# A change to a kernel

A Trainium2 kernel in Tile. Each change is traced through the code before it is run; then its result is given, and at the end why.

## The inputs

From the reference program:

~~~python
D_MODEL = 1024
BATCH = 1
SEQ = 4096
DEPTH = 1
N_META = 16
GRID_W = 64
HEAD_DIM = 64
N_Q_HEADS = 8
N_KV_HEADS = 2
GQA_GROUP = N_Q_HEADS // N_KV_HEADS
ATTN_WIDTH = N_Q_HEADS * HEAD_DIM
KV_WIDTH = N_KV_HEADS * HEAD_DIM
FOURIER_GROUPS = 8
FOURIER_GROUP_DIM = 64
FOURIER_WIDTH = FOURIER_GROUPS * FOURIER_GROUP_DIM
MIX_WIDTH = FOURIER_WIDTH + ATTN_WIDTH
IN_WIDTH = 2 * FOURIER_WIDTH + ATTN_WIDTH + 2 * KV_WIDTH + ATTN_WIDTH
SPLIT_POINTS = (FOURIER_WIDTH, 2 * FOURIER_WIDTH, 2 * FOURIER_WIDTH + ATTN_WIDTH,
                2 * FOURIER_WIDTH + ATTN_WIDTH + KV_WIDTH,
                2 * FOURIER_WIDTH + ATTN_WIDTH + 2 * KV_WIDTH)
Q_BLOCK = 128
ROPE_THETA = 10000.0
AXIS_ROT_DIM = HEAD_DIM // 2
AXIS_N_FREQ = AXIS_ROT_DIM // 2
EPS = 1e-6
kernel_name = "hymba_fnet_axial_gqa_encoder"
_drawn_inputs = setup_inputs
def setup_inputs(seed: int = 0) -> dict:
    key = jax.random.key(seed)
    ks = jax.random.split(key, 10)
    f32 = jnp.float32
    x = jax.random.normal(ks[0], (BATCH, SEQ, D_MODEL), f32)
    meta_tokens = jax.random.normal(ks[1], (N_META, D_MODEL), f32)
    norm_g = 1.0 + 0.05 * jax.random.normal(ks[2], (DEPTH, D_MODEL), f32)
    w_in = jax.random.normal(ks[3], (DEPTH, D_MODEL, IN_WIDTH), f32) * D_MODEL ** -0.5
    w_fmix = jax.random.normal(ks[4], (DEPTH, FOURIER_GROUPS, FOURIER_GROUP_DIM, FOURIER_GROUP_DIM), f32) * FOURIER_GROUP_DIM ** -0.5
    b_fmix = 0.02 * jax.random.normal(ks[5], (DEPTH, FOURIER_GROUPS, FOURIER_GROUP_DIM), f32)
    q_norm_g = 1.0 + 0.05 * jax.random.normal(ks[6], (DEPTH, HEAD_DIM), f32)
    k_norm_g = 1.0 + 0.05 * jax.random.normal(ks[7], (DEPTH, HEAD_DIM), f32)
    w_out = jax.random.normal(ks[8], (DEPTH, MIX_WIDTH, D_MODEL), f32) * MIX_WIDTH ** -0.5
    final_g = 1.0 + 0.05 * jax.random.normal(ks[9], (D_MODEL,), f32)
    return {"x": x, "meta_tokens": meta_tokens, "norm_g": norm_g, "w_in": w_in,
            "w_fmix": w_fmix, "b_fmix": b_fmix, "q_norm_g": q_norm_g, "k_norm_g": k_norm_g,
            "w_out": w_out, "final_g": final_g}
def setup_inputs(seed=0):
    import zlib
    import numpy as np
    out = dict(_drawn_inputs(seed))
    spreads = {}
    factors = {'meta_tokens': 3.13, 'norm_g': 2.687, 'b_fmix': 6.819, 'q_norm_g': 8.0, 'k_norm_g': 8.0}
    for name, (base, spread) in spreads.items():
        noise = np.random.default_rng([zlib.crc32(name.encode()), seed]).standard_normal(out[name].shape)
        drawn = base * np.exp(spread * noise) if base else spread * noise
        out[name] = __import__('jax').numpy.asarray(drawn.astype(out[name].dtype))
    for name, factor in factors.items():
        out[name] = (out[name] * factor).astype(out[name].dtype)
    return out
~~~

## The kernel

This version passes the check below. Parts that the changes do not touch are left out, as marked.

~~~python
from contextlib import ExitStack
import numpy as np
import concourse.bass as bass
import concourse.tile as tile
from concourse import mybir
from concourse.masks import make_identity
F32 = mybir.dt.float32
F16 = mybir.dt.float16
BF16 = mybir.dt.bfloat16
I32 = mybir.dt.int32
AF = mybir.ActivationFunctionType
ALU = mybir.AluOpType
AX = mybir.AxisListType
PSUM = bass.MemoryType.PSUM
DRAM = bass.MemoryType.DRAM
P = 128
D = 1024
ND = 8
# ... lines 19 to 21 left out
NT = 32
HD = 64
NH = 8
NC_, NS_ = 264, 248
# ... lines 26 to 29 left out
WS = 64.0
# ... lines 31 to 35 left out
def emit(tc, a):
    nc = tc.nc
    V, S, T, G = nc.vector, nc.scalar, nc.tensor, nc.gpsimd
    dma = nc.sync.dma_start
    top = ExitStack()
    with top:
        top.enter_context(tc.manual_schedule())
        def pool(st, name, bufs=1, space=None):
            kw = {} if space is None else {"space": space}
            return st.enter_context(tc.tile_pool(name=name, bufs=bufs, **kw))
        dr = pool(top, "dr", 1, DRAM)
        q_d = dr.tile([NT, P, NH, P], F16, name="q_d")
# ... lines 48 to 65 left out
        sh1, sh2 = pool(top, "sh1"), pool(top, "sh2", 2)
# ... lines 67 to 80 left out
        kk = []
        def k_load(runs):
            if not kk:
                kk.append(sh1.tile([P, NT + 1, 2, P], F16, tag="k", name="K0"))
# ... lines 85 to 88 left out
        ld = dict(kk=kk, k_load=k_load, sh1=sh1, sh2=sh2, acs=acs, acs_load=acs_load, cts=cts, ct_load=ct_load)
        phase_a(tc, a, pool, mm3, id16, id32, dict(
            q_d=q_d, k_d=k_d, v_d=v_d, fg_d=fg_d, ag_d=ag_d, r_d=r_d, acs_d=acs_d, ge_d=ge_d, wo_d=wo_d, ld=ld))
        phase_b(tc, a, pool, mm3, id32, id16, dict(
            q_d=q_d, k_d=k_d, v_d=v_d, fg_d=fg_d, ag_d=ag_d, mf_d=mf_d, wo_d=wo_d, ld=ld))
def phase_a(tc, a, pool, mm3, id16, id32, sc):
    nc = tc.nc
    V, S, T, G = nc.vector, nc.scalar, nc.tensor, nc.gpsimd
    dma, adma = nc.sync.dma_start, nc.scalar.dma_start
    q_d, k_d, v_d, fg_d, ag_d, r_d, acs_d, ge_d, wo_d, ld = (
        sc[n] for n in ("q_d", "k_d", "v_d", "fg_d", "ag_d", "r_d", "acs_d", "ge_d", "wo_d", "ld"))
    order = [NT, 0, 31, 15, 16, 14]
# ... lines 101 to 103 left out
        groups.append([t for t in dict.fromkeys(need) if t not in order])
# ... lines 105 to 107 left out
    with ExitStack() as st:
        wp = pool(st, "wa")
        w1 = pool(st, "a1", 1)
        w2 = pool(st, "a2", 2)
        sm = pool(st, "as", 3)
        pp = pool(st, "pp", 4, PSUM)
        pt = pool(st, "pt", 2, PSUM)
        pf = pool(st, "pf", 2, PSUM)
        wh = wp.tile([P, ND, NW], F16, name="wh")
        wl = wp.tile([P, ND, NW], F16, name="wl")
        wcs = ld["sh1"].tile([P, 2, ND, 512], F16, tag="w", name="wcs")
# ... lines 119 to 137 left out
        room = ld["sh1"].tile([P, 4, D], F32, tag="k", name="room")
# ... lines 139 to 163 left out
        def stat_store(ts):
            c0, m = pos[ts[0]], len(ts)
            ps = pt.tile([P, 512], F32, tag="pt", name="pr")
# ... lines 167 to 179 left out
        def weff(c, hf):
            wt = wts[c]
            ps = pf.tile([P, 512], F32, tag="pf", name="pw")
# ... lines 183 to 222 left out
        def xsplit(t):
# ... lines 224 to 226 left out
            S.activation(xh[:, :, :n], xt[:, :, :n], AF.Copy)
            G.tensor_tensor(out=xl[:, :, :n], in0=xt[:, :, :n], in1=xh[:, :, :n], op=ALU.subtract)
            tab = w2.tile([P, 2, 2, HD], F32, tag="tab", name="tab")
            G.tensor_tensor(out=tab[:n], in0=gt[:n], in1=cs[:n].unsqueeze(1).broadcast_to([n, 2, 2, HD]),
                            op=ALU.mult)
            xs[t] = [n, xh, xl, tab]
        def proj(t, c0, c1):
            n, xh, xl, _ = xs[t]
            ps = pp.tile([P, 512], F32, tag="pp", name="ps")
            o = ps[:n, :c1 - c0]
            for d in range(ND):
                T.matmul(o, xh[:, d, :n], wh[:, d, c0:c1], start=d == 0, stop=False)
                T.matmul(o, xh[:, d, :n], wl[:, d, c0:c1], start=False, stop=False)
                if c0:
                    T.matmul(o, xl[:, d, :n], wh[:, d, c0:c1], start=False, stop=d == ND - 1)
            for d in range(ND if c0 else 0, ND):
                T.matmul(o, xl[:, d, :n], wh[:, d, c0:c1], start=False, stop=d == ND - 1)
            return o
        live = {}
        def rot(t, src, lo, hi, w):
            n, m, tab, z = xs[t][0], hi - lo, xs[t][3], live[t]
            lo, hi = lo - z["o"], hi - z["o"]
            V.tensor_tensor(out=z["t1"][:n, lo:hi], in0=src,
                            in1=tab[:n, w, 0].unsqueeze(1).broadcast_to([n, m, HD]), op=ALU.mult)
            V.tensor_tensor(out=z["t2"][:n, lo:hi].rearrange("p h (i two)->p h i two", two=2),
                            in0=src.rearrange("p h (i two)->p h i two", two=2)[:, :, :, ::-1],
                            in1=tab[:n, w, 1].rearrange("p (i two)->p i two", two=2).unsqueeze(1)
                            .broadcast_to([n, m, HD // 2, 2]), op=ALU.mult)
        def tile_kv(t):
# ... lines 256 to 264 left out
            S.activation(z["sq"][:n, 8 - o:10 - o], kp, AF.Square, scale=rt)
            vs = w2.tile([P, 2, HD], F32, tag="vs", name="vs")
            S.activation(vs[:n], kvp[:, P:].rearrange("p (h c)->p h c", c=HD), AF.Copy, scale=rt)
            vst = vsb[pos[t] % 3]
            S.activation(vst[:n, :, 0:64], vs[:n], AF.Copy)
            G.tensor_tensor(out=vst[:n, :, 65:129], in0=vs[:n], in1=vst[:n, :, 0:64], op=ALU.subtract)
            store(v_d[t, :n], vst[:n])
            rot(t, kp, 8, 10, 1)
        def tile_q(t):
            n = xs[t][0]
            qp = proj(t, 256, 768).rearrange("p (h c)->p h c", c=HD)
            S.activation(live[t]["sq"][:n, 0:8], qp, AF.Square, scale=rw[:n, pos[t]:pos[t] + 1])
            rot(t, qp, 0, 8, 0)
        def tile_norm(t):
            n, z = xs[t][0], live[t]
            h0 = 0 if t < NT else 8
            ssq = sm.tile([P, 10], F32, tag="ssq", name="ssq")
            rq = sm.tile([P, 10], F32, tag="rq", name="rq")
            t1, t2 = z["t1"][:n], z["t2"][:n]
            G.tensor_tensor(out=t1, in0=t1, in1=t2, op=ALU.add)
            V.tensor_reduce(ssq[:n, h0:], z["sq"][:n], axis=AX.X, op=ALU.add)
            V.tensor_scalar(out=ssq[:n, h0:], in0=ssq[:n, h0:], scalar1=1.0 / HD, scalar2=EPS,
                            op0=ALU.mult, op1=ALU.add)
# ... lines 288 to 290 left out
            G.tensor_tensor(out=t1, in0=t1, in1=rq[:n, h0:].unsqueeze(2).broadcast_to([n, 10 - h0, HD]),
                            op=ALU.mult)
        def tile_gate(t, c0, dst):
            ps = proj(t, c0, c0 + 512)
            go = w2.tile([P, 512], F32, tag=f"g{c0}", name=f"g{c0}")
            S.activation(go, ps, AF.Silu, scale=rw[:, pos[t]:pos[t] + 1])
            adma(dst[t * P:(t + 1) * P], go)
        def tile_stack(t):
            n, qn, ks = xs[t][0], live[t]["t1"], ksb[pos[t] % 2]
            kn = qn[:n, 8 - live[t]["o"]:]
            if t < NT:
                qs = live[t]["qs"] = w2.tile([P, NH, 2, HD], F16, tag="qs", name="qs")
                S.activation(qs[:, :, 0], qn[:, 0:8], AF.Copy)
                V.tensor_tensor(out=qs[:, :, 1], in0=qn[:, 0:8], in1=qs[:, :, 0], op=ALU.subtract)
            S.activation(ks[:n, :, 0, 0], kn, AF.Copy)
            S.activation(ks[:n, :, 0, 1], kn, AF.Copy)
            V.tensor_tensor(out=ks[:n, :, 1, 0], in0=kn, in1=ks[:n, :, 0, 0], op=ALU.subtract)
        def tile_tr(t):
            n, ks = xs.pop(t)[0], ksb[pos[t] % 2]
            z = live.pop(t)
            kt = pt.tile([P, 8, P], F16, tag="pt", name="kt")
            for i in range(4):
                T.transpose(kt[:, i, :n], ks[:n, i // 2, i % 2].rearrange("p a b->p (a b)"), id16[:n, :n])
# ... lines 314 to 316 left out
            if t < NT:
                qt = pt.tile([P, 8, P], F16, tag="pt", name="qt")
                for h in range(NH):
                    T.transpose(qt[:, (h % 2) * 4 + h // 2], z["qs"][:, h].rearrange("p a b->p (a b)"), id16)
                qo = w2.tile([P, NH, P], F16, tag="qo", name="qo")
                S.activation(qo, qt, AF.Copy)
                adma(q_d[t], qo)
        fst = {}
        def first(i):
            return i * P + (0 if i < 4 else 5) if i < 8 else 4 * P
        def fold_load(i, k):
            n = P if i < 8 else NTAIL
            if k == 0:
                fst["rb", i] = w1.tile([P, 4, P], F32, tag="rb", name="rb")
            if k == 0 or i == 0:
                b = first(i)
                for s, o in enumerate((b, L - b - n + 1, HALF + b, HALF - b - n + 1)):
                    if i or s // 2 == k:
                        dma(fst["rb", i][:, s, :n], r_d[0:1, o:o + n].broadcast_to([P, n]))
            sg = ld["sh2"].tile([P, 2, ND, P], F32, tag="c", name="sg")
            dma(sg[:, :, :, :n], a["fx"][i, k] if i < 8 else a["ft"][k])
            fst["sg", i, k] = sg
        def fold_scale(i, k, e):
            n = P if i < 8 else NTAIL
            sg = fst["sg", i, k]
            rr = fst["rb", i][:, 2 * k + e, :n]
            if e == (0 if 4 <= i < 8 else 1):
                rr = rr[:, ::-1]
            G.tensor_tensor(out=sg[:, e, :, :n], in0=sg[:, e, :, :n],
                            in1=rr.unsqueeze(1).broadcast_to([P, ND, n]), op=ALU.mult)
        def fold_add(i, k):
            n = P if i < 8 else NTAIL
            sg = fst["sg", i, k]
            p = w1.tile([P, ND, P], F32, tag="pq", name="pq")
            V.tensor_tensor(out=p[:, :, :n], in0=sg[:, 0, :, :n], in1=sg[:, 1, :, :n], op=ALU.add)
            V.tensor_tensor(out=sg[:, 0, :, :n], in0=sg[:, 0, :, :n], in1=sg[:, 1, :, :n], op=ALU.subtract)
            fst["pd", i, k] = (p, sg[:, 0])
        def fold_hi(i, k, x):
            h = w2.tile([P, ND, P], F16, tag=f"fh{x}", name=f"fh{x}")
            fst["h", i, k, x] = h
            S.activation(h, fst["pd", i, k][x], AF.Copy)
        def fold_lo(i, k, x):
            l = w2.tile([P, ND, P], F16, tag=f"fl{x}", name=f"fl{x}")
            fst["l", i, k, x] = l
            (V if x else G).tensor_tensor(out=l, in0=fst["pd", i, k][x], in1=fst["h", i, k, x], op=ALU.subtract)
        def even_load(i):
            fst["ge", i] = w1.tile([P, 512], F32, tag="ge", name="ge")
            dma(fst["ge", i], ge_d[7 - i])
        def fproj(i, k, x):
            w, nn = (wsn, NS_) if x else (wc, NC_)
            h, l = fst.pop(("h", i, k, x)), fst.pop(("l", i, k, x))
            m = P if i < 8 else 32 + NTAIL
            ps = pf.tile([P, 512], F32, tag="pf", name="pf")
            o = ps[:m, :nn]
            for d in range(ND):
                mm3(o, h[:, d, :m], l[:, d, :m], w[0][:, d], w[1][:, d], d == 0, d == ND - 1)
            cs = slice(NC_, 512) if x else slice(0, NC_)
            if i == 8:
                for odd in range(2):
                    o = ps[32 * odd:32 * odd + NTAIL, :nn]
                    tl = w1.tile([P, NC_], F16, tag="tl", name="tl")[:, :nn]
                    th = w1.tile([P, NC_], F16, tag="th", name="th")[:, :nn]
                    lt = w1.tile([P, NC_], F16, tag="lt", name="lt")[:, :nn]
                    V.memset(tl, 0.0)
                    S.activation(th[0:NTAIL], o, AF.Copy, scale=1.0 / WS)
                    V.scalar_tensor_tensor(out=lt[0:NTAIL], in0=o, scalar=1.0 / WS, in1=th[0:NTAIL],
                                           op0=ALU.mult, op1=ALU.subtract)
                    V.tensor_copy(tl[0:NTAIL], th[0:NTAIL])
                    V.tensor_copy(tl[32:32 + NTAIL], lt[0:NTAIL])
                    V.tensor_copy(tl[64:64 + NTAIL], th[0:NTAIL])
                    dma(acs_d[odd, :, 8, 0, cs], tl)
            elif k == 0:
                f = w1.tile([P, NC_], F32, tag=f"f0{x}", name=f"f0{x}")[:, :nn]
                S.activation(f, o, AF.Copy, scale=1.0 / WS)
                fst["f", i, x] = f
            else:
                f = fst.pop(("f", i, x))
                def put(g, ty, j):
                    hl = w2.tile([P, 2, NC_], F16, tag="ahl", name="ahl")[:, :, :nn]
                    S.activation(hl[:, 0], g, AF.Copy)
                    G.tensor_tensor(out=hl[:, 1], in0=g, in1=hl[:, 0], op=ALU.subtract)
                    dma(acs_d[ty, :, j, :, cs], hl)
                g = w1.tile([P, NC_], F32, tag="fe1", name="fe1")[:, :nn]
                V.scalar_tensor_tensor(out=g, in0=o, scalar=-1.0 / WS, in1=f, op0=ALU.mult, op1=ALU.add)
                put(g, 1, i)
                g = w1.tile([P, NC_], F32, tag="fe0", name="fe0")[:, :nn]
                V.scalar_tensor_tensor(out=g, in0=o, scalar=1.0 / WS, in1=f, op0=ALU.mult, op1=ALU.add)
                if i < 4:
                    dma(ge_d[i, :, cs], g)
                else:
                    ge = fst["ge", i][:, cs]
                    h = w1.tile([P, NC_], F32, tag="fe1", name="fe1")[:, :nn]
                    V.tensor_tensor(out=h, in0=ge, in1=g, op=ALU.add)
                    put(h, 0, 7 - i + 4 * x)
                    V.tensor_tensor(out=g, in0=ge, in1=g, op=ALU.subtract)
                    put(g, 0, 7 - i + 4 * (1 - x))
        def tail():
            pd = []
            for k in range(2):
                fold_scale(8, k, 0)
# ... lines 417 to 423 stand in the diff
            for x in range(2):
                f = w1.tile([P, ND, P], F32, tag="pq", name="pq")
                V.memset(f, 0.0)
                for c0, op in ((64, ALU.add), (32, ALU.subtract)):
                    V.tensor_tensor(out=f[:, :, c0:c0 + NTAIL], in0=pd[0][:, x, :, :NTAIL],
                                    in1=pd[1][:, x, :, :NTAIL], op=op)
                mir = f[:, :, 67:69][:, :, ::-1]
                V.tensor_tensor(out=f[:, :, 0:2], in0=f[:, :, 64:66], in1=mir, op=ALU.add)
                V.tensor_copy(f[:, :, 2:3], f[:, :, 66:67])
                V.tensor_tensor(out=f[:, :, 3:5], in0=f[:, :, 64:66], in1=mir, op=ALU.subtract)
                fst["pd", 8, 0] = (f, f)
# ... lines 435 to 437 left out
        def fix_load():
            fix["wst"] = w1.tile([P, ND, P], F32, tag="pq", name="wst").rearrange("p (e g) c -> p e g c", e=2)
            fix["sgn"] = wp.tile([P, 2], F32, name="sgn")
            dma(fix["wst"], a["wst"])
            dma(fix["sgn"], a["sgn"])
        def fix_prep():
            wst, sgn = fix["wst"], fix["sgn"]
            wv = w2.tile([P, ND, P], F32, tag="xt", name="wv").rearrange("p (e g) c -> p e g c", e=2)
            wvh, wvl = (ld["sh1"].tile([P, 2, 4, P], F16, tag=t, name=n) for t, n in (("mh", "wvh"), ("ml", "wvl")))
            V.scalar_tensor_tensor(out=wv[:, 0], in0=wst[:, 0], scalar=sgn[:, 0:1], in1=wst[:, 1],
                                   op0=ALU.mult, op1=ALU.add)
            V.scalar_tensor_tensor(out=wv[:, 1], in0=wst[:, 1], scalar=sgn[:, 0:1], in1=wst[:, 0],
                                   op0=ALU.mult, op1=ALU.add)
            S.activation(wvh, wv, AF.Copy, scale=WS)
            V.scalar_tensor_tensor(out=wvl, in0=wv, scalar=WS, in1=wvh, op0=ALU.mult, op1=ALU.subtract)
            ld["wv"] = (wvh, wvl)
        def wo_load(d):
            dma(room[:, d % 2], a["wo"][d * P:(d + 1) * P])
        def wo_split(d):
            wt, hl = room[:, d % 2], room[:, 2 + d % 2].bitcast(F16).rearrange("p (w c) -> p w c", w=2)
            S.activation(hl[:, 0], wt, AF.Copy, scale=WS)
            V.scalar_tensor_tensor(out=hl[:, 1], in0=wt, scalar=WS, in1=hl[:, 0], op0=ALU.mult, op1=ALU.subtract)
# ... lines 460 to 463 left out
        def at(slot, f, *args):
            plan.setdefault(slot, []).append((f, args))
        for c, hf in [(c, hf) for c in range(4) for hf in range(2)]:
            at(c * 2 + hf, weff, c, hf)
        for i in range(8):
            b = i * PER + 2
            if i < 7:
                ts = groups[i + 1]
                ss = sm.tile([P, len(ts)], F32, tag=f"ss{len(ts)}", name="ss", bufs=1)
                for c, t in enumerate(ts):
                    d = 2 * c if i == 0 else c
# ... lines 475 to 481 stand in the diff
                at(b + 8, even_load, i)
            for k in range(2):
                o = b + 6 * k
                at(o, fold_scale, i, k, 0)
                at(o + 1, fold_scale, i, k, 1)
                at(o + 2, fold_add, i, k)
                at(o + 3, fold_hi, i, k, 0)
                at(o + 4, fold_lo, i, k, 0)
                at(o + 4, fold_hi, i, k, 1)
                at(o + 5, fold_lo, i, k, 1)
                at(o + 9, fproj, i, k, 0)
                at(o + 12, fproj, i, k, 1)
        for d in range(10):
            if d > 1:
                at(7 * PER + 2 + d, wo_split, d - 2)
            if d < 8:
                at(7 * PER + 2 + d, wo_load, d)
        b = 8 * PER + 3
        at(b, tail)
        at(b + 3, fproj, 8, 0, 0)
        at(b + 4, fproj, 8, 0, 1)
        at(b + 5, ld["ct_load"], 0)
        at(b + 5, ld["ct_load"], 1)
        at(b + 8, ld["acs_load"], 0)
        at(b + 9, fix_load)
        at(b + 14, fix_prep)
        done = 27
        def runs(ts):
            out = [(t, t + 1) for t in ts if t == NT]
            for t in sorted(ts):
                if t < NT:
                    if out and out[-1][1] == t:
                        out[-1] = (out[-1][0], t + 1)
                    else:
# ... lines 516 to 522 stand in the diff
        dma(g64, a["g"])
        V.tensor_scalar(out=g64, in0=g64, scalar1=WS, scalar2=None, op0=ALU.mult)
        for t in vsb:
            G.memset(t, 1.0)
        for t in ksb:
            G.memset(t, 0.0)
            G.memset(t[:, :, 1, 1, 0:8], 256.0)
        ss0 = wp.tile([P, 6], F32, name="ss0")
        G.memset(ss0, float(D))
        KV, QC, GA, GB = (0, 256), (256, 768), (768, 1280), (1280, 1792)
        warm = sm.tile([P, 6], F32, tag="warm", name="warm")
        S.activation(warm, ss0, AF.Copy)
# ... lines 535 to 555 left out
        stat_end(order[:3], ss0[:, 0:3])
# ... lines 557 to 593 left out
        stat_store(order[:3])
# ... lines 595 to 598 left out
        for d_, s_ in late:
            dma(d_, s_)
        late[:] = [None]
        dma(dch, a["dch"])
        for c, t in enumerate((15, 16, 14)):
            stat(t, ss0, 3 + c)
            weff_load(c)
        stat_end(order[3:6], ss0[:, 3:6])
# ... lines 607 to 610 left out
        plan[0][:0] = [(stat_store, (order[3:6],)), (fold_load, (0, 1))]
        slot = 0
        for j in range(3, NT + 1):
            t = order[j]
            if j + 2 <= NT:
                xload(order[j + 2])
            if j < NT:
                xsplit(order[j + 1])
# ... lines 619 to 624 left out
            tile_tr(order[j - 1])
# ... lines 626 to 630 left out
        tile_tr(order[-1])
        for s in sorted(plan):
            deal(s)
def phase_b(tc, a, pool, mm3, id32, id16, sc):
    nc = tc.nc
    V, S, T, G = nc.vector, nc.scalar, nc.tensor, nc.gpsimd
    dma = nc.sync.dma_start
    q_d, k_d, v_d, fg_d, ag_d, mf_d, wo_d, ld = (
        sc[n] for n in ("q_d", "k_d", "v_d", "fg_d", "ag_d", "mf_d", "wo_d", "ld"))
    LAG = 5
    with ExitStack() as st:
        bp = pool(st, "bp")
        w1 = pool(st, "b1", 1)
        w2 = pool(st, "b2", 2)
        wk = pool(st, "bw", LAG + 3)
        sm = pool(st, "bs", 2)
        pm = pool(st, "pm", 2, PSUM)
# ... lines 648 to 650 left out
        K = [ld["kk"][0], bp.tile([P, NT + 1, 2, P], F16, name="K1")]
# ... lines 652 to 656 left out
        G.memset(K[1][:, NT, :, NMETA:], 0.0)
        G.memset(VV[:, NT], 0.0)
        for t in qB:
            G.memset(t[64:P], 0.0)
        for t in nm:
            G.memset(t, 0.0)
        pairs = [(b, p) for b in range(NQB) for p in range(4)]
        def qload(b, part=(0, 1)):
            src = q_d[4 * b:4 * b + 4].rearrange("t p h c->p t h c")
# ... lines 666 to 671 left out
        def k1_load():
            dma(K[1][:, NT, :, :NMETA], k_d[NT, :, 2:4, :NMETA])
            for i in range(2):
                s = slice(16 * i, 16 * i + 16)
                dma(K[1][:, s], k_d[s, :, 2:4].rearrange("t p a c->p t a c"))
        def v_load(i):
            if i == 3:
                dma(VV[:NMETA, NT], v_d[NT, :NMETA])
            s = slice(8 * i, 8 * i + 8)
# ... lines 681 to 687 left out
        wvh, wvl = ld["wv"]
        bias, stk8 = (w2.tile([P, 512], F32, tag="mf", name=n) for n in ("bias", "stk8"))
        stk = w1.tile([P, 4, P], F32, tag="hh", name="stk")
        thl = w1.tile([P, 2, 2, 4, P], F16, tag="yo", name="thl")
        mos = w2.tile([P, 4, 512], F32, tag="ob", name="mo")
        fgs = {}
        stk8 = stk8.rearrange("p (g c)->p g c", c=P)
        def fix_load():
            dma(bias, a["bias"])
            V.memset(stk8[0:64], 0.0)
# ... lines 698 to 702 left out
        def dft_units(i, spare):
            u, odd = seq[i], int(i > 8)
            if i == 0 or unit[i] != unit[i - 1]:
                fcur["ct"] = ld["cts"].pop(0)
            ct, src = fcur["ct"], ld["acs"][odd]
            mms = []
            ps = []
# ... lines 710 to 713 left out
            def one(x, slot, chunk, w, first, last):
                if not ps:
                    ps.append((pv if spare else pp).tile([P, 512], F32, tag="o" if spare else "po", name="pd"))
                cs = slice(0, NC_) if x == 0 else slice(NC_, 512)
                r = ps[0][:, cs]
                if chunk == 8:
                    T.matmul(r, ct[0:96, x, slot], src[0:96, 8, 0, cs], start=False, stop=last,
                             skip_group_check=True)
                else:
                    T.matmul(r, ct[:, x, slot + (w == 2)], src[:, chunk, int(w == 1), cs],
                             start=first, stop=False, skip_group_check=True)
            for x in range(2):
                row = []
                for s0, c0, n, st in parts:
                    row += [(x, s0 + 2 * c, c0 + c, w) for c in range(n) for w in range(3)] + [(x, st, 8, 0)]
                mms += [z + (k == 0, k == len(row) - 1) for k, z in enumerate(row)]
            def gather():
                rows = slice(32 * odd, 32 * odd + 4) if u is LAST else slice(0, P)
                sk = stk8 if u is LAST else stk
                c = ps[0][:4 if u is LAST else P]
                S.activation(sk[rows, :, 0:64], c[:, 0:256].rearrange("p (g c)->p g c", g=4), AF.Copy, scale=FNORM)
                hi = sk[rows, :, 64:].rearrange("p g (e c)->p g e c", e=2)
                S.activation(hi[:, :, :, 0], c[:, 256:264].rearrange("p (g e)->p g e", e=2), AF.Copy, scale=FNORM)
# ... lines 737 to 749 stand in the diff
                ps = pq.tile([P, 512], F32, tag="s", name="s").rearrange("p (g c)->p g c", c=P)
            else:
                ps = pm.tile([P, 2, 512], F32, tag="m", name="m")[:, 0].rearrange("p (g c)->p g c", c=P)
            for g in range(4):
                T.transpose(ps[:, g, :n], sk[:n, g], id32[:n, :n])
# ... lines 755 to 767 stand in the diff
                if ver == 0:
                    skip = max(0, (NMETA - k0 + st - 1) // st)
                    return [(skip, P - skip, k0 + st * skip - NMETA, st)]
                return [(0, P, L - k0 - st * (P - 1) - NMETA, st)]
            if ver == 0:
                return [(0, 4, 2 * 1025 - NMETA, 2), (32, 4, 2 * 1024 + 1 - NMETA, 2)]
            return [(61, 3, L - 2 * 1027 - NMETA, 2), (28, 4, L - 2055 - NMETA, 2)]
        def rows(d, t0, n, st):
            return d[t0:t0 + st * (n - 1) + 1:st]
        def fg_load(u):
# ... lines 778 to 780 left out
            elif seq[u][0] < NMETA:
                V.memset(fgu[0:32, 0], 0.0)
            for ver in range(2):
                for p0, n, t0, st in runs_of(u, ver):
                    dma(fgu[p0:p0 + n, ver], rows(fg_d, t0, n, st))
        def mix(u, early):
            n = 64 if seq[u] is LAST else P
            mo = mos[:, 2 * (u % 2):2 * (u % 2) + 2]
            if early:
                t = [pq.tile([P, 512], F32, tag="s", name="s") for _ in range(2)]
            else:
                t = pm.tile([P, 2, 512], F32, tag="m", name="m")
                t = [t[:, i] for i in range(2)]
            for ver in range(2):
                for g in range(4):
# ... lines 796 to 809 stand in the diff
                    held.append((rows(mf_d, t0, m, st), mo[p0:p0 + m, ver]))
        flist = []
        SPARE = 8
        fcur = {}
        def f_fill():
            done = []
            for i, u in enumerate(seq):
                flist.append(("begin", i))
                flist.extend([("d", None)] * (50 if i > 8 else 52 if u is LAST else 26))
# ... lines 819 to 825 stand in the diff
                flist.insert(min(pos_ + (8 if i < 8 else 13), end), ("t", (trans, i)))
        f_fill()
        def f_step(n, heavy, early=False):
            while flist:
                k, arg = flist[0]
                if k == "begin":
                    mms, gather = dft_units(arg, arg % 2 == 0 and arg < SPARE)
                    fcur.update(mms=mms, gather=gather, i=arg)
                    if arg != 8:
                        fg_load(arg)
                elif k == "d":
                    if n == 0:
                        return
                    n -= 1
                    fcur["mms"].pop(0)()
                elif k == "gap":
                    flist.pop(0)
                    return
                elif k == "gather":
                    fcur["gather"]()
                    if arg + 1 < len(seq) and unit[arg] != unit[arg + 1] and unit[arg] + 2 < 14:
                        ld["ct_load"](unit[arg] + 2)
                    release()
                    if arg == 8:
                        ld["acs_load"](1)
                    flist.pop(0)
                    if not early:
                        return
                    continue
                else:
                    if not heavy:
                        return
                    heavy -= 1
                    f, u = arg
                    f(u, early)
                flist.pop(0)
        woh, wol = [], []
        def wo_load():
            woh.append(ld["sh1"].tile([P, ND, D], F16, tag="w", name="woh"))
            wol.extend(ld["sh2"].tile([P, 4, D], F16, tag="c", name="wol") for _ in range(2))
            for d in range(0, ND, 2):
                dma(woh[0][:, d:d + 2], wo_d[0, :, d:d + 2])
                dma(wol[d // 4][:, d % 4:d % 4 + 2], wo_d[1, :, d:d + 2])
        met, rowt = {}, []
# ... lines 870 to 876 stand in the diff
                    rs = slice(64 * e, 64 * e + 64)
                    T.matmul(t[:, e], q[rs, s, p], K[kv][rs, 4 * c:4 * c + 4, 0], start=True, stop=True)
                V.tensor_reduce(mx[:, s, :, c], t, axis=AX.X, op=ALU.max)
            def meta():
                ps = range(4) if b else range(p, p + 2)
                if p == 0:
                    met[b] = sm.tile([P, 2, 4, 4], F32, tag="met", name="met")
                t = pm.tile([P, 2, 512], F32, tag="m", name="m")
                for x in ps:
                    for e in range(2):
                        rs = slice(64 * e, 64 * e + 64)
                        for s in range(4):
                            o = 64 * x + 16 * s
                            T.matmul(t[:, e, o:o + 16], q[rs, s, x], K[x // 2][rs, NT, 0, :NMETA],
                                     start=x == ps[0] and s == 0, stop=True, skip_group_check=x > ps[0] or s > 0)
# ... lines 892 to 898 stand in the diff
                V.scalar_tensor_tensor(out=n[:, 64:72].rearrange("p (e s)->p e s", s=4),
                                       in0=m.rearrange("p s e->p e s"), scalar=-1.0 / 256.0,
                                       in1=met[b][:, :, p], op0=ALU.mult, op1=ALU.min)
            def fin():
                t = pm.tile([P, 2, 512], F32, tag="m", name="m")
                T.matmul(t[:, 0, :P], n, id16, start=True, stop=True)
                rowt.append(t)
            def put():
                t = rowt.pop()
                V.tensor_tensor(
                    out=qB[b % 2].rearrange("p s (e q) c->p e s q c", e=2)[64:72, :, :, p],
# ... lines 910 to 916 stand in the diff
        def stream(i):
            b, p = pairs[i]
            kv = p // 2
            if p == 0:
                obs[b] = w2.tile([P, 4, 512], F32, tag="ob", name="ob")
            ob = obs[b]
            out = []
            for e in range(2):
                h = 2 * p + e
                qa, qb = qA[b % 2][:, :, 4 * e + p], qB[b % 2][:, :, 4 * e + p]
                acc = []
                for t in range(NT + 1):
                    out.append(step(h, kv, t, qa, qb, acc, ob, gts[i][:, :, e * HD:(e + 1) * HD]))
            return out
        def step(h, kv, t, qa, qb, acc, ob, gate):
            d = {}
            def qk(eng):
                s = pq.tile([P, 512], F32, tag="s", name="s")
                T.matmul(s, K[kv][:, t, 0], qa, start=True, stop=False)
                T.matmul(s, K[kv][:, t, 1], qb, start=False, stop=True)
                pe = wk.tile([P, 512], F32, tag="pe", name="pe")
                rr = wk.tile([P, 512], F16, tag="rr", name="rr")
                S.activation(pe, s, AF.Exp, scale=HD ** -0.5)
                hi = pe.bitcast(BF16)[:, 1::2]
                eng.tensor_tensor(out=rr, in0=pe, in1=hi, op=ALU.subtract)
                d["hi"], d["rr"] = hi, rr
            def pvm():
                if t == 0:
                    acc.append(pv.tile([P, 512], F32, tag="o", name="o"))
# ... lines 946 to 948 left out
                for s in range(4):
                    cs = slice(s * P, (s + 1) * P)
                    c0 = s * 129
                    if s < 3:
                        T.matmul(o[:, c0:c0 + 129], hi[:, cs], va, start=t == 0 and s == 0, stop=t == NT,
                                 skip_group_check=True)
                    else:
                        T.matmul(o[:, c0:c0 + 65], hi[:, cs], vh, start=False, stop=t == NT,
                                 skip_group_check=True)
                        T.matmul(o[:, c0:c0 + 64], hi[:, cs], vl, start=False, stop=t == NT,
                                 skip_group_check=True)
                    T.matmul(o[:, c0:c0 + 65], rr[:, cs], vh, start=False, stop=t == NT, skip_group_check=True)
                if t == NT:
                    tt = w2.tile([P, 452], F32, tag="tt", name="tt")
                    rc = sm.tile([P, 4], F32, tag="rc", name="rc")
                    S.activation(tt, o[:, :452], AF.Copy)
# ... lines 965 to 967 left out
                    G.tensor_tensor(out=dst[:, 0:3], in0=tv[:, :, 0:64], in1=tv[:, :, 65:129], op=ALU.add)
                    G.tensor_tensor(out=dst[:, 0:3], in0=dst[:, 0:3], in1=gate[:, 0:3], op=ALU.mult)
                    G.tensor_tensor(out=dst[:, 3], in0=tt[:, 387:451], in1=gate[:, 3], op=ALU.mult)
                    G.tensor_tensor(out=dst, in0=dst, in1=rc.unsqueeze(2).broadcast_to([P, 4, HD]), op=ALU.mult)
# ... lines 972 to 983 left out
        def out_tr(b, s):
            mf, xr = pst[b, s]
            t = pm.tile([P, 2, 512], F32, tag="m", name="m")
            tv = t.rearrange("p a (b c)->p (a b) c", c=P)
            for j in range(8):
                src = mf[:, j * P:(j + 1) * P] if j < 4 else obs[b][:, s, (j - 4) * P:(j - 3) * P]
                T.transpose(tv[:, j], src, id32)
            mh = ld["sh1"].tile([P, 8, P], F16, tag="mh", name="mh")
            ml = ld["sh1"].tile([P, 8, P], F16, tag="ml", name="ml")
            S.activation(mh, tv, AF.Copy)
            pst[b, s] = [mh, ml, xr]
            return lambda: V.tensor_tensor(out=ml, in0=tv, in1=mh, op=ALU.subtract)
        def out_units(b, s):
            d = {}
            def one(k, j):
# ... lines 999 to 1001 left out
                cs = slice(k * 512, (k + 1) * 512)
                i, w = j // 3, j % 3
                T.matmul(d["po"], (ml if w == 2 else mh)[:, i],
                         wol[i // 4][:, i % 4, cs] if w == 1 else woh[0][:, i, cs], start=j == 0, stop=j == 23)
                if j == 23:
                    if k == 0:
                        d["hh"] = w1.tile([P, D], F32, tag="hh", name="hh")
                    V.scalar_tensor_tensor(out=d["hh"][:, cs], in0=d["po"], scalar=1.0 / WS, in1=xr[:, cs],
                                           op0=ALU.mult, op1=ALU.add)
            return [[(lambda k=k, j=j: one(k, j)) for j in range(24)] for k in range(2)], d
        def out_end(b, s, d):
            xr, hh = pst.pop((b, s))[-1], d["hh"]
            ss = sm.tile([P, 1], F32, tag="ss", name="ss")
            rf = sm.tile([P, 1], F32, tag="rf", name="rf")
            def square():
                S.activation(xr, hh, AF.Square, accum_out=ss)
            t = sm.tile([P, 1], F32, tag="r1t", name="r1t")
            h = sm.tile([P, 1], F32, tag="r1h", name="r1h")
            def guess():
                V.tensor_scalar(out=ss, in0=ss, scalar1=1.0 / D, scalar2=EPS, op0=ALU.mult, op1=ALU.add)
# ... lines 1022 to 1024 left out
            def scale():
                yo = w1.tile([P, D], F32, tag="yo", name="yo")
# ... lines 1027 to 1029 left out
            return square, guess, newton, newton, newton, scale
        def root0(y, x, t, h):
            V.tensor_scalar(out=t.bitcast(I32), in0=x.bitcast(I32), scalar1=1, scalar2=None,
                            op0=ALU.logical_shift_right)
            V.tensor_scalar(out=y.bitcast(I32), in0=t.bitcast(I32), scalar1=-1, scalar2=0x5F3759DF,
                            op0=ALU.mult, op1=ALU.add)
            V.tensor_scalar(out=h, in0=x, scalar1=-0.5, scalar2=None, op0=ALU.mult)
        def root1(y, t, h):
            V.tensor_scalar(out=t, in0=y, scalar1=y, scalar2=h, op0=ALU.mult, op1=ALU.mult)
            V.tensor_scalar(out=y, in0=t, scalar1=1.5, scalar2=y, op0=ALU.add, op1=ALU.mult)
        AT = [0, 5, 9, 15, 19, 23, 26, 30, 34, 38, 42, 45, 49, 52, 55, 58]
        MT, TR, O0, O1 = 60, 12, 15, 39
# ... lines 1042 to 1071 stand in the diff
        assert fcur["i"] >= SPARE
        def block0(g, mid):
            if g < 3:
# ... lines 1075 to 1083 stand in the diff
                dma(fgb[0], a["fgb"])
                wo_load()
                release()
        pend = []
        prev = None
        for i, (b, p) in enumerate(pairs):
            if p == 1 and b + 1 < NQB:
                qload(b + 1)
            if i > 4:
                out_load(b - 1, p)
            elif i == 4:
                load_mf(0, 0)
            gs, last = [], {}
            if i + 1 < len(pairs):
                gs, meta, red, fin, put = max_units(i + 1)
# ... lines 1099 to 1105 left out
            for j, (qk, pvm) in enumerate(stream(i)):
                qk(V if j in on_dve else G)
# ... lines 1108 to 1115 left out
                for f in gs[:n]:
                    f()
                gs = gs[n:]
# ... lines 1119 to 1136 left out
                pend.append(pvm)
                if len(pend) > LAG:
                    pend.pop(0)()
        b = NQB - 1
        hv, lv = (t[(b + 1) % 2].rearrange("p a h c->p (a h) c") for t in (qA, qB))
        def tail_tr(s, part):
            src = pst[b, s][0] if part == 0 else obs[b][:, s]
            t = pq.tile([P, 512], F32, tag="s", name="s")
            for j in range(4):
                T.transpose(t[:, j * P:(j + 1) * P], src[:, j * P:(j + 1) * P], id32)
            x = slice(4 * (2 * s + part), 4 * (2 * s + part) + 4)
            tv = t.rearrange("p (j c)->p j c", c=P)
            S.activation(hv[:, x], tv, AF.Copy)
            V.tensor_tensor(out=lv[:, x], in0=tv, in1=hv[:, x], op=ALU.subtract)
        accs = {}
        def tail_mm(s, part):
            if part == 0:
                accs[s] = pm.tile([P, 2, 512], F32, tag="m", name="m")
            for k in range(2):
                cs = slice(k * 512, (k + 1) * 512)
                for i in range(4 * part, 4 * part + 4):
                    for w in range(3):
                        T.matmul(accs[s][:, k], (lv if w == 2 else hv)[:, 8 * s + i],
                                 wol[i // 4][:, i % 4, cs] if w == 1 else woh[0][:, i, cs],
                                 start=i == 0 and w == 0, stop=i == 7 and w == 2, skip_group_check=True)
        def tail_end(s):
            acc, xr = accs.pop(s), pst.pop((b, s))[1]
            yo = w1.tile([P, D], F32, tag="yo" if s % 2 else "hh", name="yo")
            ss = sm.tile([P, 2], F32, tag="ss2", name="ss2")
            rf = sm.tile([P, 1], F32, tag="rf", name="rf")
            for k in range(2):
                cs = slice(k * 512, (k + 1) * 512)
                V.scalar_tensor_tensor(out=xr[:, cs], in0=acc[:, k], scalar=1.0 / WS, in1=xr[:, cs],
                                       op0=ALU.mult, op1=ALU.add)
                S.activation(yo[:, cs], xr[:, cs], AF.Square, accum_out=ss[:, k:k + 1])
                G.tensor_tensor(out=xr[:, cs], in0=xr[:, cs], in1=fgb[0][:, cs], op=ALU.mult)
            V.tensor_scalar(out=ss[:, 0:1], in0=ss[:, 0:1], scalar1=ss[:, 1:2], scalar2=1.0 / D,
                            op0=ALU.add, op1=ALU.mult)
            V.tensor_scalar(out=ss[:, 0:1], in0=ss[:, 0:1], scalar1=EPS, scalar2=None, op0=ALU.add)
            t = sm.tile([P, 1], F32, tag="r1t", name="r1t")
            h = sm.tile([P, 1], F32, tag="r1h", name="r1h")
# ... lines 1178 to 1180 left out
            S.activation(yo[:, 0:512], xr[:, 0:512], AF.Copy, scale=rf)
# ... lines 1182 to 1187 left out
        while pend:
            pend.pop(0)()
# ... lines 1190 to 1218 left out
def shape_constants():
# ... lines 1220 to 1227 left out
    for g in range(2):
        r = slice(g * HD, g * HD + HD)
# ... lines 1230 to 1242 left out
    order = fold_order()
    q = np.arange(4 * P + 2)
    for x, (fn, key) in enumerate(((np.cos, "ce"), (np.sin, "se"))):
        for ty in range(2):
            ks = 4 * q + (2 if ty else 4)
            mh, ml = split(fn(2 * np.pi * (np.outer(n, ks) % L) / L) * wgt[key][:, None])
            t = slice(0, 3) if x == ty else slice(3, 5)
            rows = 4 * P + np.arange(3 if x == ty else 2)
            for v in range(5):
                cols = slice(v * P, v * P + P) if v < 4 else slice(4 * P, 4 * P + 2)
                to = slice(0, P) if v < 4 else slice(1 - ty, 4, 2)
# ... lines 1254 to 1259 left out
    for x, (fn, key) in enumerate(((np.cos, "co"), (np.sin, "so"))):
        mh, ml = split((fn(2 * np.pi * (np.outer(n, ks) % L) / L) * wgt[key][:, None])[order])
        for v in range(9):
            cols = slice(v * P, v * P + P) if v < 8 else slice(NM, QUART)
            to = slice(0, cols.stop - cols.start)
# ... lines 1265 to 1336 left out
~~~

## The check

Each version is built for the chip and then run in the instruction-level simulator with its race detector on. The run must end, and the outputs must be finite and agree with the reference within bounds. A version can fail by a data race, a semaphore race, a deadlock, NaN or inf, wrong values, a read of memory that it has not written, or a refusal by the build. The simulator fills memory that was never written with NaN and refuses most reads of bytes that still belong to an earlier tile. Tile gives a tile its slot at its first write; tiles of one tag take their slots in the order in which the code first writes them, while other ready work may be reordered; a deadlock over slots is found when the kernel is built.

## Change 1, to the kernel above

~~~diff
--- before.py
+++ after.py
@@ -417,7 +417,7 @@
                 fold_scale(8, k, 1)
                 fold_add(8, k)
                 p, d = fst["pd", 8, k]
-                c = w1.tile([P, 2, ND, 8], F32, tag=f"tc{k}", name=f"tc{k}")
+                c = w1.tile([P, 2, ND, 8], F32, tag=("tl", "th")[k], name=f"tc{k}")
                 V.tensor_copy(c[:, 0, :, :NTAIL], p[:, :, :NTAIL])
                 V.tensor_copy(c[:, 1, :, :NTAIL], d[:, :, :NTAIL])
                 pd.append(c)
@@ -475,7 +475,7 @@
                     at(b + d, stat_load, t)
                     at(b + d + 2, stat, t, ss, c)
                 at(b + (8 if i == 0 else len(ts) + 1), stat_end, ts, ss)
-                at(b + (10 if i == 0 else len(ts) + 3), stat_store, ts)
+                at(b + (10 if i == 0 else 9 if len(ts) > 4 else len(ts) + 3), stat_store, ts)
             at(b + 11, fold_load, i + 1, 0)
             at(b + (17 if i < 7 else 12), fold_load, i + 1, 1)
             if i > 3:
@@ -516,7 +516,24 @@
                         out.append((t, t + 1))
             return out
         at(done * 4 + 2 - 3 * 4, ld["k_load"], runs(order[:done]))
-        ld["rest"] = runs(order[done:])
+        at((NT - 3) * 4 + 2, ld["k_load"], runs(order[done:-2]))
+        ld["rest"] = runs(order[-2:])
+        mx0 = ld["mx0"] = ld["sh1"].tile([P, 4, 2, 8], F32, tag="mx0", name="mx0")
+        def q0_load():
+            fst["q0"] = w1.tile([P, 4, P], F16, tag="rb", name="q0")
+            for e in range(2):
+                dma(fst["q0"][64 * e:64 * e + 64], q_d[0:4].rearrange("t p h c->p t h c")[0:64, :, 4 * e])
+        def max0(s, c):
+            for e in range(2):
+                rs = slice(64 * e, 64 * e + 64)
+                ps = pf.tile([P, 512], F32, tag="pf", name="pm")
+                fst["pm", e] = ps
+                T.matmul(ps, fst["q0"][rs, s], ld["kk"][0][rs, 4 * c:4 * c + 4, 0], start=True, stop=True)
+            for e in range(2):
+                V.tensor_reduce(mx0[:, s, e, c:c + 1], fst["pm", e], axis=AX.X, op=ALU.max)
+        at(b + 6, q0_load)
+        for k, (c, s_) in enumerate((c, s_) for c in (0, 3, 4, 7) for s_ in range(4)):
+            at(b + 7 + min(k, 13), max0, s_, c)
         def deal(slot):
             for f, args in plan.pop(slot, ()):
                 f(*args)
@@ -737,13 +754,10 @@
                 S.activation(hi[:, :, :, 1:], c[:, NC_:].rearrange("p (g e c)->p g e c", g=4, e=2), AF.Copy,
                              scale=FNORM)
             return [(lambda z=z: one(*z)) for z in mms], gather
-        behind, held = [], []
+        held = []
         def release():
             while held:
                 dma(*held.pop(0))
-        def catch_up():
-            while behind:
-                behind.pop(0)()
         def trans(u, early):
             n, sk = (64, stk8) if seq[u] is LAST else (P, stk)
             if early:
@@ -755,13 +769,8 @@
             th, tl, thr, tlr = (thl[:, i, k, :, :n] for i in range(2) for k in range(2))
             S.activation(th, ps[:, :, :n], AF.Copy)
             S.activation(thr, th[:, :, ::-1], AF.Copy)
-            def rest():
-                V.tensor_tensor(out=tl, in0=ps[:, :, :n], in1=th, op=ALU.subtract)
-                G.tensor_copy(tlr, tl[:, :, ::-1])
-            if early:
-                behind.append(rest)
-            else:
-                rest()
+            V.tensor_tensor(out=tl, in0=ps[:, :, :n], in1=th, op=ALU.subtract)
+            G.tensor_copy(tlr, tl[:, :, ::-1])
         def runs_of(i, ver):
             if seq[i] is not LAST:
                 k0, st, _ = seq[i]
@@ -796,14 +805,8 @@
                     mm3(t[ver][:n, g * P:(g + 1) * P], thl[:, ver, 0, g, :n], thl[:, ver, 1, g, :n],
                         wvh[:, ver, g], wvl[:, ver, g], True, True)
             for ver in range(2):
-                if early:
-                    S.activation(mo[:n, ver], t[ver][:n], AF.Copy, scale=1.0 / WS)
-                else:
-                    V.scalar_tensor_tensor(out=mo[:n, ver], in0=t[ver][:n], scalar=1.0 / WS, in1=bias[:n],
-                                           op0=ALU.mult, op1=ALU.add)
-            if early:
-                G.tensor_tensor(out=mo[:n], in0=mo[:n], in1=bias[:n].unsqueeze(1).broadcast_to([n, 2, 512]),
-                                op=ALU.add)
+                V.scalar_tensor_tensor(out=mo[:n, ver], in0=t[ver][:n], scalar=1.0 / WS, in1=bias[:n],
+                                       op0=ALU.mult, op1=ALU.add)
             G.tensor_tensor(out=mo[:n], in0=mo[:n], in1=fgs.pop(u)[:n], op=ALU.mult)
             for ver in range(2):
                 for p0, m, t0, st in runs_of(u, ver):
@@ -819,7 +822,7 @@
                 flist.append(("gather", i))
                 if i != 8:
                     done.append((len(flist), i))
-                flist.extend([("gap", None)] * (12 if i == 8 else int(8 < i < 17)))
+                flist.extend([("gap", None)] * (16 if i == 8 else int(8 < i < 17)))
             for pos_, i in reversed(done):
                 end = len(flist)
                 flist.insert(min(pos_ + (21 if i < 8 else 34), end), ("t", (mix, i)))
@@ -870,7 +873,7 @@
         def max_units(i):
             b, p = pairs[i]
             kv, q, n = p // 2, qP[b % 2], nm[i % 2]
-            mx = sm.tile([P, 4, 2, 8], F32, tag="mx", name="mx")
+            mx = ld["sh1"].tile([P, 4, 2, 8], F32, tag="mx0", name="mx") if i else ld["mx0"]
             def grp(s, c):
                 t = pm.tile([P, 2, 512], F32, tag="m", name="m")
                 for e in range(2):
@@ -892,7 +895,7 @@
                 mb = met[b][:, :, ps[0]:ps[-1] + 1]
                 V.tensor_reduce(mb, t[:, :, 64 * ps[0]:64 * ps[-1] + 64].rearrange("p e (x s k)->p e x s k", s=4, k=16),
                                 axis=AX.X, op=ALU.max)
-                V.tensor_scalar(out=mb, in0=mb, scalar1=-1.0 / 256.0, scalar2=None, op0=ALU.mult)
+                S.activation(mb, mb, AF.Copy, scale=-1.0 / 256.0)
             def red():
                 m = sm.tile([P, 4, 2], F32, tag="mm", name="mm")
                 V.tensor_reduce(m, mx, axis=AX.X, op=ALU.max)
@@ -910,7 +913,7 @@
                     in0=t[64:72, 0, :P].unsqueeze(1).unsqueeze(1).broadcast_to([8, 2, 4, P]),
                     in1=id32[64:72, 64:72].rearrange("p (e s)->p e s", s=4).unsqueeze(3).broadcast_to([8, 2, 4, P]),
                     op=ALU.mult)
-            order = [(s, c) for c in (0, 3, 4, 7, 1, 2, 5, 6) for s in range(4)]
+            order = [(s, c) for c in ((0, 3, 4, 7, 1, 2, 5, 6) if i else (2, 6, 1, 5)) for s in range(4)]
             first = p == 0 or (b == 0 and p == 2)
             return [(lambda s=s, c=c: grp(s, c)) for s, c in order], [meta] if first else [], red, fin, put
         obs = {}
@@ -1042,30 +1045,26 @@
         NORM = [9, 13, 17, 21, 28, 32]
         fgb = []
         qload(0, (0,))
+        ld["k_load"](ld["rest"])
+        fix_load()
         f_step(50, 0)
         gs, meta, red, fin, put = max_units(0)
         gs += meta
         n = 0
-        INIT = 11
+        INIT = 20
         while gs:
-            gs.pop(0)()
-            catch_up()
-            if gs:
-                gs.pop(0)()
-            f_step(INIT, 1, True)
+            for f in gs[:2]:
+                f()
+            gs = gs[2:]
+            f_step(INIT, 2, True)
             n += 1
             if n == 1:
-                fix_load()
-                ld["k_load"](ld["rest"])
-            elif n == 4:
                 qload(0, (1,))
-            elif n == 13:
+            elif n == 7:
                 v_load(0)
                 gload(0)
-        catch_up()
         red()
         f_step(22, 1, True)
-        catch_up()
         fin()
         f_step(12, 0, True)
         put()
@@ -1075,9 +1074,8 @@
                 v_load(g + 1)
             if g == 8:
                 k1_load()
-            catch_up()
             if 6 <= g < 4 * 66:
-                f_step(3 if g % 2 else 2, 1 if mid else 0)
+                f_step(3 if g % 3 else 2, 1 if mid else 0)
             if not flist and not fgb:
                 assert g < 4 * 66 - 6
                 fgb.append(w2.tile([P, D], F32, tag="fgb", name="fgb"))
~~~

### Trace

1. Hunks in order:
   - `tail`: the two `tc{k}` tiles move to w1 tags "tl" and "th".
   - `stat_store` slot becomes 9 for groups of more than four tiles.
   - A second `k_load` at slot `(NT - 3) * 4 + 2`, `rest` cut to `order[-2:]`, a new `mx0` tile in sh1, `q0` in w1 tag "rb", and `max0` on the two pf banks.
   - `trans` loses `behind`/`catch_up`; `mix` always uses V with `bias`.
   - Gap 12 becomes 16.
   - `mx` moves to sh1 tag "mx0", one slot.
   - `meta` scales `mb` on S.
   - Pair 0's group order loses c = 0, 3, 4, 7.
   - The opening loop has INIT 20, heavy 2, loads moved earlier, and a different `f_step` rate in `block0`.

2. Tags "tl" and "th". `tl` is [P, 264] F16, 528 bytes; `tc` is 2·8·8·4 = 512 bytes, so it fits. `tc0` and `tc1` are written by `V.tensor_copy` and last read by the V adds and subtracts inside `tail`. The next tile of tag "tl" is written by `V.memset(tl, 0.0)` in `fproj(8, 0, 0)`, three slots later, and `th` by S after that. All readers of the old tiles stand earlier in the program, so each release can be met. Closed.

3. `stat_store` slot. Five tiles: `stat_end` at b+6, store at b+9 (was b+8). Six: unchanged at 9. Seven: `stat_end` at b+8, store at b+9. The reader of `r_d` is `fold_load(i + 1, 0)` at b+11, still later. Closed.

4. Does the slot-118 `k_load` read `k_d` tiles not yet stored? The first load sits at `27*4 + 2 - 12` = 98, which places slot `(j-3)*4 + 2` in trip j. Slot 118 belongs to j = 32. `runs(order[27:-2])` covers order[27..30]; `tile_tr(order[j - 1])` emits order[30] at j = 31. The last two, order[31] and order[32], remain for `rest`, loaded in phase_b by `ld["k_load"](ld["rest"])`. 27 + 4 + 2 = 33, every tile once. Closed. The body of `k_load` is partly left out.

5. Does K0 meet `room`, which shares sh1 tag "k"? K0 still gets its first write at slot 98, as before. The later call appends to the same tile because of `if not kk`. K0's first write did not move earlier.

6. Value of PER is left out. The offset `b + 11` for the next `fold_load` and the last `wo_split` before 98 (7·PER + 11) point to 12. Then b = 99, `q0_load` is at 105, and `max0` runs at 106 to 119, with k = 13, 14, 15 together at 119. With PER 11 `max0` would start at 98, in the same slot as `k_load` but appended after it. So `kk[0]` exists.

7. Has K0 the tiles `max0` reads? c = 0, 3, 4, 7 means tiles 0–3, 12–15, 16–19, 28–31. `order` starts `[NT, 0, 31, 15, 16, 14]`. The groups follow the fold: for i = 1, `first` is 128, which touches tiles 0, 1, 30, 31, 16, 17, 13, 14; i = 2 and 3 go on to 2, 29, 18, 12 and 3, 28, 19, 11. All sixteen fall in the first four groups, far within order[:27]. The lines that build `groups` are partly left out, but `need` can only come from these ranges. Closed.

8. `q0`. Tag "rb": old tile 4·128·4 = 2048 bytes, q0 1024 bytes. The last "rb" tile is `fst["rb", 8]`, made at `fold_load(8, 0)` and last read by G in `fold_scale(8, 1, 1)` inside `tail` (slot 99). q0's first write is at 105, so its wait is on earlier instructions. Source: `[0:64, :, 4 * e]` is [64, 4, 128], as is `q0[64e:64e+64]`. Is it the right head? `qt` index is `(h % 2) * 4 + h // 2`: head 0 at 0, head 1 at 4, with rows 0–63 the high half. Pair 0 uses heads 0 and 1, so this matches `q[rs, s, p]` in `grp`. Both halves of partitions are written. Tiles 0–3 of `q_d` were stored long before.

9. `max0` PSUM. Each call writes two separate pf tiles (one bank each, two slots), each with `start=True, stop=True`. Rows 0–63 and 64–127 are different row tiles; the Trainium skill's PSUM page warns against two row tiles writing one bank, and here they are in two banks. V reads both, then the next call reuses the slots. The last `fproj` on pf, `fproj(7, 1, 1)`, is at slot 86 + 6 + 12 = 104. No unmet slot wait. The reduce is [P, 512] to [P, 1], legal for V from PSUM.

10. `mx0` contents. Slot c of each (s, e) is written for c = 0, 3, 4, 7 in phase_a and, through `grp`, for c = 2, 6, 1, 5 in phase_b. 16 + 16 = 32 groups, all eight columns before `red` reads `[P, 4, 2, 8]`. For i ≥ 1 the single slot passes to the next `mx` after `red` of the earlier pair; writers and reader are V in program order. `mx0` lives in sh1, a pool of `top`, so leaving phase_a does not end it. Space: +256 bytes in sh1, −1 KiB of "tc" tags in phase_a, −512 bytes of `sm` in phase_b.

11. `trans` and `mix`. `rest` becomes inline: S writes `th` from `ps`, V writes `tl`, G copies SBUF to SBUF. V's PSUM read follows S's read of the same bank; Tile orders them. In `mix`, V reads one PSUM operand plus `bias`. Is `bias` written? `fix_load()` is now before the first `f_step`, ahead of any `mix`. Value: t/WS + bias, as before. No printed caller of `catch_up` remains.

12. `meta`. V reduces into `mb`, S scales in place by −1/256, V reads it in `red`. SBUF operand, float scale, Copy: legal, and ordered by tile tracking.

13. Opening loop. `gs` = 16 + 1 meta = 17, so 9 trips. `n == 1` and `n == 7` are both reached, so `qload(0, (1,))`, `v_load(0)` and `gload(0)` run. Does `assert fcur["i"] >= SPARE` hold? `f_step(50, 0)` is not early and returns at gather 0 after 26 units. Heavies stand 13 and 15 elements apart, so 20 units meet at most two, and heavy 2 never cuts a call short. Nine trips give 26 + 180 = 206. Unit 8 begins after 8·26 = 208; `mix` of 6 stands at 202, already done. `f_step(22, 1, True)` takes two units, gather 7, then begin 8. So `fcur["i"]` is 8, and the last `pv` use by a spare unit, unit 6, was gathered at 182.

14. `assert g < 4 * 66 - 6`. Remaining units: about 52 + 450 − 20 = 482. At 8/3 per call that is 181 calls, plus 16 + 8 gaps, about ten gathers and waits for heavies, against 252 available. Formerly, at 2.5, about 191 + 20 + the same waits. Four extra gaps are outweighed by the faster rate. Closed as far as the printed lines go.

15. Weighing: no access found without a writer or a satisfiable wait. The riskiest new access is `max0` reading K0 and q0 in phase_a; `at(done * 4 + 2 - 3 * 4, ld["k_load"], …)` and `at(b + 6, q0_load)` place their writes before it. What stays open are the left-out lines that fix PER and `groups`. A pass is forecast.

Verdict before the run: it passes the check (chance of passing: 83 in 100).

### Result

The version passed the check. It also gave the right result on a Trainium2 chip.

## Why change 1 passed

A near version read memory that it had not written, or went out of bounds:

~~~text
RuntimeError: Attempt to read data for sbuf tensor bias_7967 (id: 856) accessed memory that's potentially conflicting with
  - wv_7566 (line 445, 
~~~

From that version to this one:

~~~diff
--- before.py
+++ after.py
@@ -1047,4 +1047,5 @@
         qload(0, (0,))
         ld["k_load"](ld["rest"])
+        fix_load()
         f_step(50, 0)
         gs, meta, red, fin, put = max_units(0)
@@ -1059,6 +1060,4 @@
             n += 1
             if n == 1:
-                fix_load()
-            elif n == 2:
                 qload(0, (1,))
             elif n == 7:
~~~

The most fragile new order is between `dma(bias, a["bias"])` in `fix_load` and the first `mix`. `f_step(50, 0)` takes the 26 units of `dft_units(0, …)` and returns at its gather, with no heavy item run. `f_fill` places `trans(0)` after 7 further units and `mix(0)` after 20. With `INIT = 20` and heavy 2, the first `f_step(INIT, 2, True)` reaches both: `mix(0)` already runs in trip 1, and its V instructions read `in1=bias[:n]`.

This version calls `fix_load()` before `f_step(50, 0)`, so the load precedes every reader in the code and Tile orders the pair. The near version called it under `if n == 1:`, after that first call. `mix(0)` then read `bias` before anything had written it. The message says so: `bias_7967` conflicts with `wv_7566`, phase_a's tile, whose bytes were still there.

In the kernel before the change the late `fix_load` was safe. `INIT = 11` with heavy 1 reached only `trans(0)` in trip 1. The deciding rule comes from the check and the message: most reads, V's read of `bias` among them, may not touch bytes that an earlier tile still owns.

The trace in hindsight. The forecast was right. Step 11 decided it: "`fix_load()` is now before the first `f_step`, ahead of any `mix`". Its order holds, although it did not count that `mix(0)` falls in trip 1. Step 15 ranked `max0` as the riskiest access; the near run points to `bias` as an equally sharp one.

Recounted: 26 + 180 = 206, unit 8 begins after 208, `mix` of 6 at 182 + 20 = 202, and 482 units at 8/3 per call give 181 calls of 252. Step 14's figure for the old rate is only slightly loose: 482 at 2.5 gives 193, not 191, which leaves its comparison standing.

Steps 4, 6, 7 and 14 lean on left-out lines (`k_load`'s body, PER, `groups`, the length of `seq`); the pass settles those doubts for this program, and the right chip result agrees.

To carry over. When a change raises how many queued units one call consumes, recount which queued item the first call now reaches, and check that the load of every tile that item reads stands earlier in the code.
